# A change to a kernel

A Trainium2 kernel in raw Bass. Each change is traced through the code before it is run; then its result is given, and at the end why.

## The inputs

From the reference program:

~~~python
D_MODEL = 2048
BATCH = 1
SEQ = 256
DEPTH = 1
CHUNK = 64
N_MIXERS = 4
CONV_KERNEL = 31
LN_EPS = 1e-5
RWKV_HEAD_DIM = 64
RWKV_HEADS = D_MODEL // RWKV_HEAD_DIM
DECAY_LORA = 96
AAA_LORA = 96
GATE_LORA = 256
GN_EPS = 64e-5
SHORT_KERNEL = 3
FOX_HEAD_DIM = 128
FOX_HEADS = D_MODEL // FOX_HEAD_DIM
Q_BLOCK = 128
D_FF = 4 * D_MODEL
RMS_EPS = 1e-6
D_MIX = D_MODEL
D_POOL = D_MIX // 2
POOL_WINDOWS = (2, 4, 8, 16)
N_POOL_GROUPS = len(POOL_WINDOWS)
POOL_GROUP = D_POOL // N_POOL_GROUPS
D_ATTN = D_MIX - D_POOL
N_HEADS = 8
HEAD_DIM = D_ATTN // N_HEADS
IDX_HEADS = 16
IDX_DIM = 64
INDEXER_SCALE = (IDX_HEADS * IDX_DIM) ** -0.5
MAX_TOPK = 256
N_BUCKETS = 32
MAX_DISTANCE = 128
PEER_HEADS = 8
PEER_KEYS = 128
N_EXPERTS = PEER_KEYS * PEER_KEYS
PEER_QDIM = 256
PEER_HALF = PEER_QDIM // 2
PEER_TOPK = 16
PEER_CHUNK = 128
ALPHA = (2 * DEPTH) ** 0.25
BETA = (8 * DEPTH) ** -0.25
NEG_INF = -1e30
D_IN = sum(SPLIT_SIZES)
_drawn_inputs = setup_inputs
def setup_inputs(seed=0):
    out = dict(first_inputs(seed))
    for name, value in second_inputs(seed + 1).items():
        if name != "x":
            out[name + "_2"] = value
    return out
def setup_inputs(seed=0):
    import zlib
    import numpy as np
    out = dict(_drawn_inputs(seed))
    spreads = {}
    factors = {'norm1_g': 3.041,
     'cc_b_in': 3.117,
     'cc_ln_g': 2.944,
     'cc_ln_b': 3.298,
     'ln2_b_2': 2.79,
     'norm2_g': 3.358,
     'cc_dw_b': 3.354,
     'cc_b_out': 3.996}
    for name, (base, spread) in spreads.items():
        noise = np.random.default_rng([zlib.crc32(name.encode()), seed]).standard_normal(out[name].shape)
        drawn = base * np.exp(spread * noise) if base else spread * noise
        out[name] = __import__('jax').numpy.asarray(drawn.astype(out[name].dtype))
    for name, factor in factors.items():
        out[name] = (out[name] * factor).astype(out[name].dtype)
    return out
~~~

## The kernel

This version passes the check below. Parts that the changes do not touch are left out, as marked.

~~~python
from contextlib import ExitStack
import concourse.bass as bass
from concourse import mybir
F32 = mybir.dt.float32
F32R = mybir.dt.float32r
U32 = mybir.dt.uint32
ACT = mybir.ActivationFunctionType
ALU = mybir.AluOpType
AX = mybir.AxisListType.X
P = 128
TOK = 256
NT = TOK // P
D = 2048
KT = D // P
D_FF = 4 * D
TAPS = 31
PAD = TAPS - 1
PE_TAPS, LAST_TAPS = 2, 11
CONV_STEPS = 2 * (TAPS - PE_TAPS + 2)
LAST_STEPS = 2 * (TAPS - LAST_TAPS + 1)
LN_EPS, RMS_EPS = 1e-5, 1e-6
ALPHA = 2 ** 0.25
HEADS = 8
IDX_HEADS = 16
IDX_DIM = 64
IDX_SCALE = (IDX_HEADS * IDX_DIM) ** -0.5
TOPK = 64
NEG = -1e30
TAKEN = -3e38
WINDOWS = (2, 4, 8, 16)
BUCKETS = 32
PEER_HEADS = 8
PEER_TOPK = 16
KEYS = 128
SLOTS = PEER_HEADS * PEER_TOPK
RING = 8
DENSE = 1472
CUTS = (0, 512, 1024, DENSE)
PIECES = len(CUTS) - 1
EARLY = CUTS[2]
REST = D - DENSE
V_SLOTS = 4
G_IN, G_OUT, G_MLP, G_PROJ, G_MIX, G_QRY, G_END = 0, 8, 12, 44, 54, 58, 62
SUBS = 8
PARTS = 4
PART = TOK // 2 // PARTS
HALF = SLOTS // 2
SHARE = HALF // PARTS
# ... lines 49 to 56 stand in the diff
C_ID, C_ONE, C_IOTA, C_CAUSAL, C_CNT, C_HOT, C_ALPHA, C_END = 0, 128, 256, 384, 896, 1920, 2304, 2432
V_N1, V_N2, V_FIN, V_BV, V_BG, V_DWB, V_LNG, V_LNB, V_BOUT, V_L1G, V_L1B, V_PSC, V_END = (
    0, 16, 32, 48, 64, 80, 96, 112, 128, 144, 160, 176, 184)
PROJ_ORDER = (8, 9, 0, 1, 4, 5, 2, 3, 6, 7)
CHOSEN = ((0, 0, 0), (1, 0, 0), (0, 0, 1), (1, 0, 1), (0, 1), (0, 2), (0, 3), (1, 1), (1, 2), (1, 3))
SCORED = ((0, 0, 0), (1, 0, 0), (0, 0, 1), (1, 0, 1), (0, 1), (1, 1), (0, 2), (1, 2), (0, 3), (1, 3))
def build(nc, a, out):
    with ExitStack() as ctx:
        def sem(name):
            return ctx.enter_context(nc.semaphore(name))
        def at(name, offset, shape, dtype=F32):
            return nc.alloc_sbuf_tensor_at(name, [shape[0], *shape[1:]], dtype, offset=offset)
        KB = 1024
        base = (nc.sbuf_base + 63) // 64 * 64
        o_x, o_t, o_ah, o_al = base, base + 16 * KB, base + 32 * KB, base + 48 * KB
        o_raw, o_hi, o_lo = base + 64 * KB, base + 96 * KB, base + 112 * KB
        o_z = base + 128 * KB
        o_c = o_z + 64 * KB
        X = at("X", o_x, [P, KT, TOK])
        T = at("T", o_t, [P, KT, TOK])
        fold = T[:, KT - 4:KT]
        A = at("A", o_ah, [P, 2, KT, TOK], F32R)
        assert o_al == o_ah + KT * TOK * 4
        A_hi, A_lo = A[:, 0], A[:, 1]
        raw = at("raw", o_raw, [P, 4, 4, 512])
        w_hi = at("w_hi", o_hi, [P, 4, 2, 512], F32R)
        w_lo = at("w_lo", o_lo, [P, 4, 2, 512], F32R)
        cst = at("cst", o_c, [P, C_END])
        o = o_c + C_END * 4
        VT = at("VT", o, [P, V_END]); o += V_END * 4
        dwT = at("dwT", o, [P, KT, 32]); o += KT * 32 * 4
        mean_sb = at("mean_sb", o, [P, TOK]); o += TOK * 4
        root = at("root", o, [P, TOK]); o += TOK * 4
        rstd = at("rstd", o, [P, TOK]); o += TOK * 4
        rb = at("rb", o, [BUCKETS, HEADS]); o += 64
        warm = at("warm", o, [P, 8]); o += 64
        assert o <= nc.sbuf_usable_end, (o, nc.sbuf_usable_end)
        ident = cst[:, C_ID:C_ID + P]
        ones = cst[:, C_ONE:C_ONE + P]
        alpha_id = cst[:, C_ALPHA:C_ALPHA + P]
        xnat = at("xnat", o_z + 16 * KB, [P, NT, D])
        xsc = at("xsc", o_z + 32 * KB, [P, NT, D])
        dwn = at("dwn", o_z + 56 * KB, [P, D // 4])
        vrow = at("vrow", o_al + 8 * KB, [P, 2, P])
        rbB = at("rbB", o_z + 44 * KB, [BUCKETS, HEADS, P])
        xstat = at("xstat", o_al + 13 * KB, [P, NT, 8])
        brow = at("brow", o_z + 32 * KB, [P, HEADS, 384])
# ... lines 104 to 157 left out
        ering = at("ering", o, [P, 2, RING], U32); o += 64
# ... lines 159 to 163 left out
        pick = at("pick", o, [P, PARTS, P]); o += 2 * KB
# ... lines 165 to 167 left out
        member = at("member", o, [P, PARTS]); o += 64
        stack = at("stack", o, [P, PART]); o += 128
        eid_half = at("eid_half", o, [P, HALF]); o += 256
        eidf = eid_half[:, 0:32]
        part_eid = at("part_eid", o, [P, HALF], U32); o += 256
        part_gate = at("part_gate", o_z + 16 * KB - 1536, [P, PARTS, PARTS, SHARE])
# ... lines 174 to 176 left out
        rows_split = at("rows_split", o_hi, [P, RING // 2, D])
        rows_act = at("rows_act", o_ah, [P, RING // 2, D])
        rows_raw = at("rows_raw", o_raw, [P, RING // 2, D])
        def row(t, j):
            if j < RING // 2:
                return rows_split[:, j, :]
            return (rows_raw if t else rows_act)[:, j - RING // 2, :]
        part_row = {**{f"s{j}": rows_split[:, j, :] for j in range(4)}, **{f"r{j}": rows_raw[:, j, :] for j in range(4)},
                    "x1": at("row_x1", o_z + 40 * KB, [P, D])[:], "x2": at("row_x2", o_z + 56 * KB, [P, D])[:],
                    "x3": at("row_x3", o_z + 16 * KB, [P, D])[:], "x4": at("row_x4", o_z + 24 * KB, [P, D])[:]}
        def last_use(name):
            return TOK // 2 + HALF + max(n for n, used in enumerate(PART_ROWS) if used == name)
        wmat = at("wmat", base, [P, NT * PARTS, KEYS, PART])
# ... lines 190 to 197 left out
        vrows = at("vrows", o_z + 16 * KB, [P, RING, REST])
        assert RING * REST * 4 <= 18 * KB
# ... lines 200 to 239 left out
        subk_in, subT_ps, subT_ok, hn_ps, hn_ok = sems("subk_in", "subT_ps", "subT_ok", "hn_ps", "hn_ok")
        key_ps, key_ok, gcen_ok, gexp_ok, eid_ok = sems(
            "key_ps", "key_ok", "gcen_ok", "gexp_ok", "eid_ok")
        row_in = sems(*[f"row_in{j}" for j in range(RING)])
        row_used, ering_ok, gelu_ok, coef_ok = sems("row_used", "ering_ok", "gelu_ok", "coef_ok")
        keyT_ps, keyT_ok, coefT_ps, coefT_ok, oh_ok, quad_ps, mat_ok = sems(
            "keyT_ps", "keyT_ok", "coefT_ps", "coefT_ok", "oh_ok", "quad_ps", "mat_ok")
# ... lines 247 to 275 left out
        def _(sp):
# ... lines 277 to 293 left out
            with sp.Fori(1, G_OUT) as g:
# ... lines 295 to 297 left out
            with sp.Fori(0, 4) as g:
                for c in range(4):
                    chunk(c, w_co, g, g + G_OUT)
            with sp.Fori(0, 4) as q:
                for part, view in enumerate((w_1, w_2)):
                    with sp.Fori(0, 4) as g:
# ... lines 304 to 309 left out
            with sp.Fori(0, 4) as g:
# ... lines 311 to 325 left out
            sp.wait_ge(row_used, RING + TOK // 2 + HALF + 3 * SHARE)
            value_rows(0, 0)
            sp.wait_ge(row_used, RING + NT * SLOTS)
            for i in range(1, V_SLOTS):
                value_rows(i, i)
            with sp.Fori(1, KEYS // V_SLOTS) as r:
# ... lines 332 to 344 left out
        def _(pool):
            def low_weights(first, end):
                with pool.Fori(first, end) as G:
# ... lines 348 to 351 left out
            def centred_and_summed():
                pool.wait_ge(n_meansb["lnc"], 1)
                for first, end in ((0, 4), (4, 8), (8, 12), (12, 14)):
                    if first == 12:
                        pool.wait_ge(conv_step, 7 * CONV_STEPS)
                    nc.gpsimd.tensor_tensor(Z[:, first:end, :], Z[:, first:end, :],
                                            mean_sb[:].unsqueeze(1).broadcast_to([P, end - first, TOK]), ALU.add
                                            ).then_inc(n_cent["lnc"], 1)
                for n, (first, end, other) in enumerate(((0, 4, 4), (0, 4, 8), (0, 2, 2), (0, 1, 1))):
                    pool.wait_ge(n_sq["lnc"], min(n + 2, 3))
                    pool.wait_ge(n_cent["lnc"], 4 + n)
                    nc.gpsimd.tensor_tensor(T[:, first:end, :], T[:, first:end, :], T[:, other:other + end - first, :], ALU.add
# ... lines 364 to 367 left out
            def gather(table, t, first, n):
                with pool.Fori(0, n // (2 * RING)) as r:
                    for half in range(2):
                        nc.gpsimd.tensor_copy(ering[:, half, :],
                                              eid[:, t, bass.ds((2 * r + half) * RING + first % SLOTS, RING)]
                                              ).then_inc(ering_ok, 1)
                        pool.wait_ge(ering_ok, 2 * r + (half + 1 + first // RING))
                        for j in range(RING):
                            pool.wait_ge(row_used, (2 * r + half) * RING + (first + j + 1))
# ... lines 377 to 389 left out
            for n, name in enumerate(PART_ROWS):
                N = SLOTS + HALF + n
                half = N // RING % 2
                if n % RING == 0:
                    nc.gpsimd.tensor_copy(ering[:, half, :], part_eid[:, n:n + RING]).then_inc(ering_ok, 1)
                    pool.wait_ge(ering_ok, N // RING + 1)
                if name == "x3":
                    pool.wait_ge(alpha_ps, 1)
                    pool.wait_ge(rest_ok, 1)
                if name == "x4":
                    pool.wait_ge(alpha_ps, 2)
                before = [m for m in range(n) if PART_ROWS[m] == name]
                pool.wait_ge(row_used, RING + max([N - RING] + [SLOTS + HALF + m for m in before]) + 1)
                pool.indirect_dma_start(part_row[name], None, a["peer_u"][0],
                                        bass.IndirectOffsetOnAxis(ering[:, half, n % RING:n % RING + 1], 0)
                                        ).then_inc(row_in[n % RING], 16)
            def value_gathers(Q, u, t):
                N = Q + NT * SLOTS // RING
                for j in (2 * u, 2 * u + 1):
                    pool.wait_ge(row_used, N * RING + (j + 1))
                    pool.sem_inc(passed, 1)
                nc.gpsimd.tensor_copy(vring[:, u, :],
                                      eid[:, t, bass.ds((Q - t * (SLOTS // RING)) * RING + 2 * u, 2)]
# ... lines 413 to 419 left out
            pool.wait_ge(row_used, RING + NT * SLOTS)
# ... lines 421 to 423 left out
            half = SLOTS // RING
            for t in range(NT):
                with pool.Fori(1 if t == 0 else half, half * (t + 1)) as Q:
# ... lines 427 to 429 left out
        def _(pe):
# ... lines 431 to 456 left out
            def groups(hi, lo, G0, n, ready, base=0, step=1, order=(0, 1, 2, 3), hooks={}, both=None):
                if n == 1:
                    return group(hi, lo, G0, ready, base, step, order, hooks, both)
                with pe.Fori(0, n) as g:
# ... lines 461 to 525 left out
            with pe.Fori(1, 7) as g:
# ... lines 527 to 554 left out
            with pe.Fori(1, 4) as q:
# ... lines 556 to 684 left out
            def tokens_turned(first):
                for r in range(first, first + 4):
                    if r >= 4:
                        pe.wait_ge(hn_ok, r - 3)
# ... lines 689 to 702 left out
            def second_head():
                pe.wait_ge(bank_free[3], G_QRY + 2)
                pe.wait_ge(hn_ok, 8)
# ... lines 706 to 762 left out
                for k in range(2):
                    last = nc.tensor.transpose(misc[t][:, k * P:(k + 1) * P], eijs[:, t, k, :], ident)
                last.then_inc(keyT_ps, 1)
            acc = ((bank[0], bank[1], misc[0]), (bank[2], bank[3], misc[1]))
            def turn_weights():
                pe.wait_ge(coef_ok, 1)
                nc.tensor.transpose(misc[2][:, 0:P], coef[:, 0, :], ident).then_inc(coefT_ps, 1)
            def alpha_tokens(t):
                for c in range(PIECES):
                    last = nc.tensor.matmul(acc[t][c][:, 0:CUTS[c + 1] - CUTS[c]], alpha_id,
                                            hnat[:, t, CUTS[c]:CUTS[c + 1]], start=True, stop=False)
                last.then_inc(alpha_ps, 1)
            def part_tokens(q):
                for c in range(4):
                    pe.wait_ge(hn_ok, 9 + max(4 * q + c - 1, 0))
                    nc.tensor.matmul((bank[2], misc[1])[c % 2][:], pick[:, q, :], hnat[:, 1, 512 * c:512 * c + 512],
                                     start=True, stop=True).then_inc(hn_ps, 1)
            def to_parts(src, at_col, n):
                pe.wait_ge(half_ok, n)
                for q in range(PARTS):
                    last = nc.tensor.matmul(bank[3][:, at_col + q * HALF:at_col + (q + 1) * HALF], pick[:, q, :], src,
                                            start=True, stop=True)
                last.then_inc(half_ps, 1)
            def part_weights(q):
                pe.wait_ge(coef_ok, 3 + q)
                pe.wait_ge(mat_ok, 2 + min(TOK // 2 // 4 + q * PART // 4, EARLY_STEPS + 1))
                nc.tensor.matmul(misc[2][:, 0:PART], coef[:, 1, :], ident[:, q * PART:(q + 1) * PART], start=True, stop=False)
                nc.tensor.matmul(misc[2][:, 0:PART], part_coef[:], stack[:], start=False, stop=True).then_inc(coefT_ps, 1)
            def quads(first, rounds):
                with pe.Fori(first, first + rounds) as r:
                    for h in range(2):
                        q = 2 * r + h
                        if 2 * first < EARLY_STEPS:
                            pe.wait_ge(oh_ok, 13 * q + 13)
                        else:
                            pe.wait_ge(oh_ok, 5 * q + (8 * EARLY_STEPS + 5))
                        pe.wait_ge(mat_ok, q + 1)
                        for i in range(4):
                            last = nc.tensor.matmul(misc[2 + h][:, i * P:(i + 1) * P], hot[:, h, 1, i, :],
                                                    hot[:, h, 0, i, :], start=True, stop=True)
                        last.then_inc(quad_ps, 1)
            for m in range(4):
                pe.wait_ge(bank_free[m], G_END + 1)
            turn_keys(0)
            part_tokens(0)
            pe.wait_ge(key_neg_ok, 1)
            alpha_tokens(0)
# ... lines 810 to 835 stand in the diff
                cols = slice(CUTS[c], CUTS[c + 1])
                vh, vl = v_hi[u % 2][:, cols], v_lo[:, u, cols]
                dst = acc[t][c][:, 0:CUTS[c + 1] - CUTS[c]]
                gh, gl = g_hi[:, u % 2, t, :], g_lo[:, u % 2, t, :]
                nc.tensor.matmul(dst, gh, vh, start=False, stop=False)
                nc.tensor.matmul(dst, gh, vl, start=False, stop=False)
                return nc.tensor.matmul(dst, gl, vh, start=False, stop=stop)
            def value_products(R, keys):
                for u in keys:
                    pe.wait_ge(glo_ok, 4 * R + (u + 1))
                    pe.wait_ge(vlo_ok, 4 * R + (u + 1))
                    for c in range(PIECES):
                        for t in range(NT):
                            last = products(u, c, t)
                        last.then_inc(piece_used, 1)
            with pe.Fori(0, KEYS // 4 - 1) as R:
                value_products(R, range(4))
            value_products(KEYS // 4 - 1, range(3))
            pe.wait_ge(glo_ok, KEYS)
            pe.wait_ge(vlo_ok, KEYS)
            for t in range(NT):
                for c in range(PIECES):
                    products(3, c, t, stop=True).then_inc(mixed_ok, 1)
        @block.scalar
        def _(act):
            def round_sub(G, s, raw_count):
                act.wait_ge(raw_in[s // 2], raw_count)
                if s >= 4:
                    act.wait_ge(sub_used, G * 7 + (s - 3))
                elif s == 3:
                    if not (isinstance(G, int) and G == 0):
                        act.wait_ge(bank_done[3], G)
                elif not (isinstance(G, int) and G == 0):
                    act.wait_ge(sub_used, G * 7 + (s - 2))
                nc.scalar.copy(w_hi[:, s % 4], raw[:, s // 2, 2 * (s % 2):2 * (s % 2) + 2, :]).then_inc(hi_done, 1)
            def ahead(G, now, then, last=False, middle=None, first=3):
                for s in range(first, SUBS):
                    round_sub(G, s, now)
                if middle:
                    middle()
                if not last:
                    for s in range(3):
                        round_sub(G + 1, s, then)
            def landed(G):
                return (G + 9) * 16
            def squares(n, src, first, end):
                nc.scalar.activation(T[:, first:end, :], src[:, first:end, :], ACT.Square).then_inc(n_sq[n], 1)
# ... lines 883 to 963 left out
            with act.Fori(1, 7) as g:
# ... lines 965 to 987 left out
            for c, (first, end) in enumerate(CHUNKS):
                act.wait_ge(n_out["lnc"], c + 1)
                for k in range(first, end):
                    nc.scalar.activation(T[:, k, :], Z[:, k, :], ACT.Silu, bias=VT[:, V_LNB + k:V_LNB + k + 1],
                                         scale=VT[:, V_LNG + k:V_LNG + k + 1]).then_inc(silu_ok, 1)
                act.wait_ge(silu_ok, end)
                nc.scalar.copy(B_hi[:, first:end, :], T[:, first:end, :]).then_inc(n_hi["lnc"], 1)
# ... lines 995 to 1020 left out
            def mlp_out(q):
                with act.Fori(0, 4) as g:
# ... lines 1023 to 1028 left out
            with act.Fori(1, 3) as q:
# ... lines 1030 to 1107 left out
            with act.Fori(G_MIX, G_QRY - 1) as G:
# ... lines 1109 to 1128 left out
            def head_scores(h):
                for t in range(NT):
                    act.wait_ge(key_ps, SCORED.index((t, 0, h)) + 1)
                    scores(misc[2 * h + t], t, 2 * h, 2)
            def group_scores(g):
                for t in range(NT):
                    act.wait_ge(key_ps, SCORED.index((t, g)) + 1)
                    scores(misc[2 * (g % 2) + t], t, 4 * g, 4)
            def tokens_out(first):
                for r in range(first, first + 4):
                    act.wait_ge(hn_ps, r + 1)
                    nc.scalar.copy(hnat[:, r // 4, 512 * (r % 4):512 * (r % 4) + 512], misc[r % 4][:]).then_inc(hn_ok, 1)
            query_out(0, 0)
            query_out(0, 1)
            act.wait_ge(subT_ps, 1)
            nc.scalar.copy(subT[:], misc[3][:, 0:2 * P].rearrange("p (i k) -> p i k", i=2)).then_inc(subT_ok, 1)
            head_scores(0)
            query_out(0, 2)
            tokens_out(0)
            query_out(0, 3)
            tokens_out(4)
            head_scores(1)
            for g in range(1, 4):
                if g > 1:
                    group_scores(g - 1)
                for m in range(4):
                    query_out(g, m)
            group_scores(3)
            def hot_quad(t, r, h):
                q, first = 2 * r + (h + 32 * t), 8 * r + 4 * h
                act.wait_ge(quad_ps, q + 1)
                act.sem_inc(passed, 1)
                for k in range(2):
                    for i in range(4):
                        nc.scalar.activation(hot[:, h, k, i, :], cst[:, C_IOTA:C_IOTA + KEYS], ACT.Abs,
                                             bias=neg_key[:, k, bass.ds(first + i, 1)]).then_inc(oh_ok, 1)
                act.wait_ge(oh_ok, 13 * q + 8)
                act.sem_inc(passed, 1)
                nc.scalar.activation(hot[:, h], hot[:, h], ACT.Relu, bias=cst[:, C_IOTA + 1:C_IOTA + 2], scale=-2.0
                                     ).then_inc(oh_ok, 1)
                act.wait_ge(oh_ok, 13 * q + 9)
                act.sem_inc(passed, 1)
                for i in range(4):
                    nc.scalar.activation(hot[:, h, 0, i, :], hot[:, h, 0, i, :], ACT.Copy,
                                         scale=coefT[:, t, bass.ds(first + i, 1)]).then_inc(oh_ok, 1)
            def weights_out(t, q, r, h):
                act.wait_ge(quad_ps, 2 * r + (h + 8 * q + 32 * t + 3))
# ... lines 1176 to 1187 stand in the diff
                act.wait_ge(row_used, RING + SLOTS * t + end)
                nc.scalar.activation(gelu[:, t, first:end], dots[:, t, first:end], ACT.Gelu).then_inc(gelu_ok, 1)
            def part_gelu(q):
                weigh(1, HALF + q * SHARE, HALF + (q + 1) * SHARE)
            def part_coefT(q):
                act.wait_ge(coefT_ps, 2 + q)
                nc.scalar.copy(coefT[:, 1, q * PART:(q + 1) * PART], misc[2][:, 0:PART]).then_inc(coefT_ok, 1)
            def part_tokens_out(q):
                for c in range(4):
                    act.wait_ge(hn_ps, 8 + 4 * q + c + 1)
                    nc.scalar.copy(hpart[q % 2][:, 512 * c:512 * c + 512], (bank[2], misc[1])[c % 2][:]).then_inc(hn_ok, 1)
            def keys_out(t):
                act.wait_ge(keyT_ps, t + 1)
                nc.scalar.mul(neg_key[:], misc[t][:, 0:2 * P].rearrange("p (s n) -> p s n", s=2), -1.0).then_inc(key_neg_ok, 1)
                if t:
                    nc.scalar.copy(keyT[:], misc[t][:, 0:2 * P].rearrange("p (s n) -> p s n", s=2)).then_inc(keyT_ok, 1)
                act.wait_ge(key_neg_ok, t + 1)
            def soft(t):
                act.wait_ge(gcen_ok, t + 1)
                nc.scalar.activation(gate[:, t, :], gate[:, t, :], ACT.Exp).then_inc(gexp_ok, 1)
            def value_high(R, u, cols):
                if cols.start == 0:
                    act.wait_ge(part_in[u], 16 * R + 32)
                    act.wait_ge(piece_used, 12 * R + (3 * u + 2))
                nc.scalar.copy(v_hi[u % 2][:, cols], v_raw[:, u, cols]).then_inc(vhi_ok, 1)
            def weights_high(R, u):
                act.wait_ge(piece_used, 12 * R + (3 * u + 3))
                nc.scalar.copy(g_hi[:, u % 2].rearrange("p t (q n) -> p (t q) n", q=PARTS),
                               wmat[:, :, bass.ds(4 * R + u, 1), :].rearrange("p t o n -> p t (o n)")).then_inc(ghi_ok, 1)
            act.wait_ge(eid_ok, CHOSEN.index((0, 3)) + 1)
            nc.scalar.copy(pick[:].rearrange("p q (b n) -> p q b n", b=PARTS), ident.rearrange("p (q n) -> p q n", q=PARTS)
                           .unsqueeze(2).broadcast_to([P, PARTS, PARTS, PART])).then_inc(hn_ok, 1)
            part_tokens_out(0)
            soft(0)
            keys_out(0)
            weigh(0, 0, SLOTS)
            act.wait_ge(coefT_ps, 1)
            nc.scalar.copy(coefT[:, 0, :], misc[2][:, 0:P]).then_inc(coefT_ok, 1)
            act.sem_inc(mat_ok, 2)
            act.wait_ge(coefT_ok, 1)
            for h in range(2):
                hot_quad(0, 0, h)
            for q in range(3):
# ... lines 1231 to 1245 stand in the diff
                part_quads(1, q, False)
            part_gelu(2)
            early, late = slice(0, EARLY), slice(EARLY, DENSE)
            act.wait_ge(row_used, RING + last_use("x2") + 1)
# ... lines 1250 to 1261 stand in the diff
            weights_high(0, 0)
            for u in range(1, 4):
                value_high(0, u, early)
                weights_high(0, u)
                value_high(0, u, late)
            act.wait_ge(coefT_ps, 2 + PARTS)
            nc.scalar.copy(coef[:, 1, :], misc[3][:, 0:P]).then_inc(coefT_ok, 1)
            with act.Fori(1, KEYS // 4) as R:
                for u in range(4):
                    value_high(R, u, early)
                    weights_high(R, u)
                    value_high(R, u, late)
            load_table(ACT.Sqrt, 5)
            for t in range(NT):
                act.wait_ge(var_ok, t + 1)
                nc.scalar.activation(fstat[:, t, 3:4], fstat[:, t, 2:3], ACT.Sqrt).then_inc(rt_ok, 1)
        @block.vector
        def _(dve):
            step = Steps(dve, dve_step)
            V = nc.vector
            def over_tiles(tile, n):
                return tile.unsqueeze(1).broadcast_to([P, n, tile.shape[1]])
            def normalise(n, src, sums, pair, scaled, low):
                def less_rest(c):
                    first, end = CHUNKS[c]
                    tiles = src[:, first:end, :]
                    step(V.tensor_tensor(tiles, tiles, over_tiles(pair[:, 0, :], end - first), ALU.add))
                dve.wait_ge(n_meansb[n], 3)
                less_rest(0)
                dve.wait_ge(n_var[n], 1)
                V.scalar_tensor_tensor(rstd[:], sums[:, 0:TOK], LN_EPS, pair[:, 1, :], ALU.add, ALU.subtract
                                       ).then_inc(n_eps[n], 1)
                less_rest(1)
                dve.wait_ge(n_root[n], 1)
                step(V.reciprocal(rstd[:], root[:]))
                scaled(0)
                scaled(1)
                for c in range(2, len(CHUNKS)):
                    less_rest(c)
                    low(c - 2)
                    scaled(c)
                for c in range(len(CHUNKS) - 2, len(CHUNKS)):
                    low(c)
            def reciprocal_root(n, ps, eps, done):
                dve.wait_ge(done, 1)
                V.tensor_scalar(rstd[:], ps[:, 0:TOK], eps, None, ALU.add).then_inc(n_eps[n], 1)
                dve.wait_ge(n_root[n], 1)
                step(V.reciprocal(rstd[:], root[:]))
            def low_part(n, c, src, hi, lo):
                first, end = CHUNKS[c]
                dve.wait_ge(n_hi[n], c + 1)
                V.tensor_tensor(lo[:, first:end, :], src[:, first:end, :], hi[:, first:end, :].bitcast(F32), ALU.subtract
                                ).then_inc(n_op[n], (end - first) // 2)
# ... lines 1315 to 1331 left out
            dve.sem_inc(row_used, RING)
            V.memset(warm[:], 1.0).then_inc(warm_xeps_ok, 1)
            step(V.memset(upad[:, :, 0:PAD], 0.0), hold=False)
            for c in range(4):
                dve.wait_ge(part_in[c], 16)
                x1 = xnat[:, 1, 512 * c:512 * c + 512]
                V.tensor_tensor_reduce(out=T[:, 8 + 2 * c:10 + 2 * c, :].rearrange("p k n -> p (k n)"), in0=x1, in1=x1, scale=1.0,
# ... lines 1339 to 1401 left out
            with dve.Fori(0, 6) as g:
# ... lines 1403 to 1407 left out
            def conv_scaled(c):
                first, end = CHUNKS[c]
                V.tensor_tensor(Z[:, first:end, :], Z[:, first:end, :], over_tiles(rstd[:], end - first),
# ... lines 1411 to 1607 left out
            def mix_scaled(c):
                first, end = CHUNKS[c]
                step(V.tensor_tensor(X[:, first:end, :], X[:, first:end, :], over_tiles(rstd[:], end - first), ALU.mult))
                for k in range(first, end):
# ... lines 1612 to 1662 left out
            rounds = SLOTS // RING
            def expert_dots(t, first, n):
                for r in range(first, first + n):
                    N = r + t * rounds
                    for j in range(RING):
                        dve.wait_ge(row_in[j], 16 * N + 16)
                        V.tensor_tensor_reduce(out=row(t, j), in0=row(t, j), in1=hnat[:, t, :], scale=1.0,
                                               scalar=0.0, op0=ALU.mult, op1=ALU.add,
                                               accum_out=dots[:, t, r * RING + j:r * RING + j + 1]
                                               ).then_inc(row_used, 1)
            iota = cst[:, C_IOTA:C_IOTA + KEYS]
            def part_dots(q, first, n):
                dve.wait_ge(hn_ok, 9 + 4 * (q + 1))
                for i in range(q * SHARE + first, q * SHARE + first + n):
                    N = SLOTS + HALF + i
                    dve.wait_ge(row_in[i % RING], 16 * (N // RING) + 16)
                    V.tensor_tensor_reduce(out=part_row[PART_ROWS[i]], in0=part_row[PART_ROWS[i]], in1=hpart[q % 2][:],
                                           scale=1.0, scalar=0.0, op0=ALU.mult, op1=ALU.add,
                                           accum_out=dots[:, 1, HALF + i:HALF + i + 1]).then_inc(row_used, 1)
            def membership():
                step(V.tensor_reduce(member[:], ident.rearrange("p (b n) -> p b n", b=PARTS), AX, ALU.add), hold=False)
                step(V.tensor_reduce(stack[:], ident.rearrange("p (b n) -> p n b", b=PARTS), AX, ALU.add), hold=False)
                step(V.memset(coef[:, 1, HALF:SLOTS], 0.0), hold=False)
                step(V.memset(part_coef[:], 0.0))
                V.tensor_scalar(rest[:], hnat[:, :, DENSE:D], ALPHA, None, ALU.mult).then_inc(rest_ok, 1)
            def experts_to_parts():
                step(V.scalar_tensor_tensor(eid_half[:], eijs[:, 1, 0, HALF:SLOTS], float(KEYS), eijs[:, 1, 1, HALF:SLOTS],
                                            ALU.mult, ALU.add))
                dve.sem_inc(half_ok, 1)
            def of_members(col):
                return V.tensor_tensor(part_gate[:], bank[3][:, col:col + 256].rearrange("p (q b s) -> p q b s", q=PARTS, b=PARTS),
                                       member[:].unsqueeze(1).unsqueeze(3).broadcast_to([P, PARTS, PARTS, SHARE]), ALU.mult)
            def experts_in_parts():
                dve.wait_ge(half_ps, 1)
                step(of_members(0))
                step(V.tensor_reduce(eid_half[:].rearrange("p (q s) -> p q s", q=PARTS),
                                     part_gate[:].rearrange("p q b s -> p q s b"), AX, ALU.add))
                V.tensor_copy(part_eid[:], eid_half[:]).then_inc(eid_ok, 1)
            def gates_in_parts():
                dve.wait_ge(half_ps, 2)
                step(of_members(256))
                dve.sem_inc(half_ok, 1)
            def one_hots(r):
                for h in range(2):
                    q = 2 * r + (h + 32)
                    dve.wait_ge(quad_ps, q + 1)
                    V.tensor_tensor(hot[:, h, 1], iota.unsqueeze(1).broadcast_to([P, 4, KEYS]),
                                    keyT[:, 1, bass.ds(8 * r + 4 * h, 4)].unsqueeze(2)
                                    .broadcast_to([P, 4, KEYS]), ALU.is_equal).then_inc(oh_ok, 1)
                    for i in range(4):
                        V.tensor_scalar(hot[:, h, 0, i, :], iota,
                                        keyT[:, 0, bass.ds(8 * r + (4 * h + i), 1)],
                                        coefT[:, 1, bass.ds(8 * r + (4 * h + i), 1)],
                                        ALU.is_equal, ALU.mult).then_inc(oh_ok, 1)
# ... lines 1717 to 1719 left out
            def part_coefficients(q):
                dve.wait_ge(gelu_ok, 3 + q)
                dve.wait_ge(coefT_ps, 1 + q)
                mine = slice(HALF + q * SHARE, HALF + (q + 1) * SHARE)
                V.tensor_tensor(part_coef[:, HALF:SLOTS].rearrange("p (b s) -> p b s", b=PARTS), part_gate[:, q],
                                gelu[:, 1, mine].unsqueeze(1).broadcast_to([P, PARTS, SHARE]), ALU.mult).then_inc(coef_ok, 1)
            def value_low(R, u):
                dve.wait_ge(vhi_ok, 8 * R + (2 * u + 2))
                V.tensor_tensor(v_lo[:, u], v_raw[:, u], v_hi[u % 2][:].bitcast(F32),
                                ALU.subtract).then_inc(vlo_ok, 1)
            def weights_low(R, u):
                dve.wait_ge(ghi_ok, 4 * R + (u + 1))
                V.tensor_tensor(g_lo[:, u % 2].rearrange("p t (q n) -> p (t q) n", q=PARTS),
                                wmat[:, :, bass.ds(4 * R + u, 1), :].rearrange("p t o n -> p t (o n)"),
                                g_hi[:, u % 2].bitcast(F32).rearrange("p t (q n) -> p (t q) n", q=PARTS),
                                ALU.subtract).then_inc(glo_ok, 1)
            def gathered(R, t, u):
                N = R + NT * rounds
                for j in (2 * u, 2 * u + 1):
                    dve.wait_ge(row_in[j], 16 * N + 16)
                    dve.wait_ge(row_used, N * RING + (RING + j))
                    V.scalar_tensor_tensor(rest[:, t, :], vrows[:, j, :],
                                           coef[:, t, bass.ds((R - t * rounds) * RING + j, 1)],
                                           rest[:, t, :], ALU.mult, ALU.add).then_inc(row_used, 1)
            choose(0, 0, 0)
            choose(1, 0, 0)
            choose(0, 0, 1)
            dve.wait_ge(hn_ok, 8)
            expert_dots(0, 0, 1)
            choose(1, 0, 1)
            expert_dots(0, 1, 1)
            choose(0, 1)
            expert_dots(0, 2, 2)
            choose(0, 2)
            expert_dots(0, 4, 3)
            choose(0, 3)
            dve.sem_inc(gcen_ok, 1)
            expert_dots(0, 7, 5)
            choose(1, 1)
            expert_dots(0, 12, 4)
            gates(0)
            expert_dots(1, 0, 1)
            coefficients(0, SLOTS)
            expert_dots(1, 1, 1)
            choose(1, 2)
            expert_dots(1, 2, 2)
            choose(1, 3)
            dve.sem_inc(gcen_ok, 1)
            experts_to_parts()
            membership()
            expert_dots(1, 4, 1)
            experts_in_parts()
# ... lines 1772 to 1799 stand in the diff
            weights_low(0, 0)
            gathered(0, 0, 0)
            for u in range(1, 4):
                weights_low(0, u)
                value_low(0, u)
                gathered(0, 0, u)
            for t in range(NT):
                dve.wait_ge(coefT_ok, 1 + (PARTS + 1) * t)
                with dve.Fori(t * rounds if t else 1, (t + 1) * rounds) as R:
                    for u in range(4):
                        weights_low(R, u)
                        value_low(R, u)
                        gathered(R, t, u)
            def norm_stats(t):
                f = fstat[:, t, :]
                for c in range(2):
                    cols = slice(c * REST % 512, REST if c else REST % 512)
                    step(V.bn_stats(bn[:, t, PIECES + c, :], rest[:, t, cols]), hold=False)
                for c in range(PIECES):
                    dve.wait_ge(mixed_ok, PIECES * t + c + 1)
                    step(V.bn_stats(bn[:, t, c, :], acc[t][c][:, 0:CUTS[c + 1] - CUTS[c]]), hold=c == PIECES - 1)
                step(V.bn_aggr(f[:, 0:2], bn[:, t]))
                V.tensor_scalar(f[:, 2:3], f[:, 1:2], LN_EPS, None, ALU.add).then_inc(var_ok, 1)
            acc = ((bank[0], bank[1], misc[0]), (bank[2], bank[3], misc[1]))
            def norm_out(t, half):
                f = fstat[:, t, :]
                if half == 0:
                    dve.wait_ge(rt_ok, t + 1)
                    step(V.reciprocal(f[:, 4:5], f[:, 3:4]))
                for c in range(2 * half, 2 * half + 2):
                    cols = slice(CUTS[c], CUTS[c + 1]) if c < PIECES else slice(DENSE, D)
                    src = acc[t][c][:, 0:cols.stop - cols.start] if c < PIECES else rest[:, t, :]
                    step(V.scalar_tensor_tensor(y[:, t, cols], src, f[:, 0:1], gb[0][:, cols], ALU.subtract, ALU.mult),
                         hold=c % 2)
                cols = slice(half * D // 2, (half + 1) * D // 2)
                V.scalar_tensor_tensor(y[:, t, cols], y[:, t, cols], f[:, 4:5], gb[1][:, cols],
                                       ALU.mult, ALU.add).then_inc(y_ok, 1)
            dve.wait_ge(row_used, (NT + 2) * (SLOTS // RING) * RING + RING)
            norm_stats(0)
            norm_stats(1)
            dve.wait_ge(gb_in, 32)
            for t in range(NT):
                for half in range(2):
                    norm_out(t, half)
def shape_table():
    import numpy as np
    t = np.zeros((P, C_END), np.float32)
# ... lines 1847 to 1886 left out
~~~

## The check

Each version is built for the chip and then run in the instruction-level simulator with its race detector on. The run must end, and the outputs must be finite and agree with the reference within bounds. A version can fail by a data race, a semaphore race, a deadlock, NaN or inf, wrong values, a read of memory that it has not written, or a refusal by the build. The simulator fills memory that was never written with NaN and refuses most reads of bytes that still belong to an earlier tile. The race detector takes semaphore waits and drains, with what follows from them, as order. Queue order serves between TensorE's matmuls and transposes, except in the row-tile case below; on another engine it does not order a compute instruction's write after an earlier compute instruction's read, whatever the distance. It also counts as data races, when nothing orders them, two engines on one PSUM bank and 32-partition quadrant, reads included; two matmuls from different row tiles of one tiling mode into one bank and quadrant; and two Pool instructions in which different Q7 cores both read or both write the same 16 partitions, the cores being counted from each operand's start partition. A wait on an engine's compute instruction covers its earlier compute instructions. Most reads of SBUF or PSUM bytes last written under another tensor's name are refused, padding included.

## Change 1, to the kernel above

~~~diff
--- before.py
+++ after.py
@@ -49,8 +49,8 @@
 PART_ROWS = ("s0 s1 s2 s3 r0 r1 r2 r3 " * 2
              + "s0 s1 s2 s3 x1 x2 r2 r3 " * 2
              + "s0 s1 s2 s3 x1 x2 x3 s0 s1 s2 s3 x1 x2 x3 x4 s0 "
-             + "s1 s2 s3 x1 x2 x3 x4 s0 s1 s2 s3 x1 x3 x4 s0 s1").split()
-EARLY_STEPS = TOK // 2 // 4 + 2 * PART // 4
+             + "s1 s2 s3 x1 x2 x3 x4 s0 s1 s2 s3 x1 x3 x4 s2 s3").split()
+EARLY_STEPS = TOK // 2 // 4 + 2 * PART // 4 + 4
 SHIFT_TILES = 12
 TO_MEAN = -KT / SHIFT_TILES
 CHUNKS = ((0, 2), (2, 4), (4, 8), (8, 12), (12, 16))
@@ -810,26 +810,28 @@
             turn_weights()
             quads(0, 8)
             to_parts(eid_half[:], 0, 1)
-            quads(8, 8)
+            quads(8, 6)
             to_parts(gate[:, 1, HALF:SLOTS], 256, 2)
-            pe.wait_ge(hn_ok, 13)
+            part_tokens(1)
+            quads(14, 2)
+            pe.wait_ge(hn_ok, 9 + 4 * 2)
             turn_keys(1)
             pe.wait_ge(keyT_ok, 1)
-            part_tokens(1)
             for q in range(2):
-                part_weights(q)
                 part_tokens(2 + q)
                 if q:
                     pe.wait_ge(half_ok, 3)
                     pe.wait_ge(hn_ok, 9 + 4 * PARTS)
                     alpha_tokens(1)
+                part_weights(q)
                 quads(16 + 4 * q, 4)
             part_weights(2)
             pe.wait_ge(coefT_ok, PARTS)
-            quads(24, 1)
+            quads(24, 2)
+            quads(26, 1)
             part_weights(3)
             pe.wait_ge(coefT_ok, 1 + PARTS)
-            quads(25, 7)
+            quads(27, 5)
             pe.wait_ge(mat_ok, 2 + 2 * SLOTS // 4)
             nc.tensor.transpose(misc[3][:, 0:P], coefT[:, 1, :], ident).then_inc(coefT_ps, 1)
             def products(u, c, t, stop=False):
@@ -1176,12 +1178,12 @@
                 act.sem_inc(passed, 1)
                 nc.scalar.copy(wmat[:, t * PARTS + q, :, bass.ds(8 * r + 4 * h, 4)].rearrange("p i n -> p n i"),
                                misc[2 + h][:].rearrange("p (n i) -> p n i", n=4)).then_inc(mat_ok, 1)
-            def part_quads(t, q, more):
-                with act.Fori(0, 4 if more else 3) as r:
+            def part_quads(t, q, more, first=0, end=None):
+                with act.Fori(first, end or (4 if more else 3)) as r:
                     for h in range(2):
                         weights_out(t, q, r, h)
                         hot_quad(t, r + (4 * q + 1), h)
-                if not more:
+                if not more and not end:
                     for h in range(2):
                         weights_out(t, q, 3, h)
             def weigh(t, first, end):
@@ -1231,15 +1233,16 @@
                 part_quads(0, q, True)
             soft(1)
             load_table(ACT.Gelu, 4)
-            part_quads(0, 3, False)
-            keys_out(1)
-            weigh(1, 0, HALF)
+            part_quads(0, 3, False, end=2)
             act.wait_ge(eid_ok, len(CHOSEN))
             part_tokens_out(1)
+            weigh(1, 0, HALF)
+            part_quads(0, 3, False, first=2)
+            keys_out(1)
             for q in range(2):
                 part_gelu(q)
+                part_tokens_out(2 + q)
                 part_coefT(q)
-                part_tokens_out(2 + q)
                 act.wait_ge(coefT_ok, 2 + q)
                 for h in range(2):
                     hot_quad(1, 4 * q, h)
@@ -1250,12 +1253,18 @@
             value_high(0, 0, early)
             value_high(0, 0, late)
             part_coefT(2)
+            act.wait_ge(coefT_ok, PARTS)
+            for h in range(2):
+                hot_quad(1, 8, h)
+            act.wait_ge(row_used, RING + last_use("s1") + 1)
+            part_quads(1, 2, False, end=1)
             part_gelu(3)
-            for h in range(2):
-                weights_out(1, 2, 0, h)
+            for r in range(1, 3):
+                for h in range(2):
+                    weights_out(1, 2, r, h)
             part_coefT(3)
             for q in range(2, 4):
-                with act.Fori(1 if q == 2 else 0, 4) as r:
+                with act.Fori(3 if q == 2 else 0, 4) as r:
                     for h in range(2):
                         weights_out(1, q, r, h)
             act.wait_ge(mat_ok, 2 + 2 * SLOTS // 4)
@@ -1772,28 +1781,31 @@
             expert_dots(1, 5, 3)
             gates(1)
             dve.sem_inc(half_ok, 1)
-            part_dots(0, 0, SHARE)
+            part_dots(0, 0, SHARE - 2)
+            gates_in_parts()
+            part_dots(0, SHARE - 2, 2)
             coefficients(1, HALF)
-            part_dots(1, 0, 2)
-            gates_in_parts()
+            part_dots(1, 0, 1)
             part_coefficients(0)
-            part_dots(1, 2, SHARE - 2)
-            part_dots(2, 0, 7)
+            part_dots(1, 1, SHARE - 1)
+            part_dots(2, 0, 6)
             part_coefficients(1)
-            part_dots(2, 7, SHARE - 7)
-            part_dots(3, 0, SHARE - 2)
+            part_dots(2, 6, SHARE - 6)
+            part_dots(3, 0, 11)
             part_coefficients(2)
+            part_dots(3, 11, SHARE - 13)
             value_low(0, 0)
             part_dots(3, SHARE - 2, 2)
             dve.wait_ge(keyT_ok, 1)
             dve.wait_ge(coefT_ok, PARTS)
+            dve.wait_ge(oh_ok, 13 * EARLY_STEPS)
             with dve.Fori(EARLY_STEPS // 2 - 16, EARLY_STEPS // 2 - 15) as r:
                 one_hots(r)
             part_coefficients(3)
-            with dve.Fori(EARLY_STEPS // 2 - 15, EARLY_STEPS // 2 - 12) as r:
+            with dve.Fori(EARLY_STEPS // 2 - 15, 3 * PART // RING) as r:
                 one_hots(r)
             dve.wait_ge(coefT_ok, 1 + PARTS)
-            with dve.Fori(EARLY_STEPS // 2 - 12, 16) as r:
+            with dve.Fori(3 * PART // RING, 16) as r:
                 one_hots(r)
             dve.wait_ge(rest_ok, 1)
             dve.wait_ge(coef_ok, 2 + PARTS)
~~~

### Trace

**Step 1. Hunks in order.**
- Constants: `PART_ROWS` entries 62 and 63 go from `s0 s1` to `s2 s3`. `EARLY_STEPS` goes from 32+16 = 48 to 52 (PART = 32, SHARE = 16, HALF = 64).
- PE: `quads(8, 8)` splits into `quads(8, 6)` and `quads(14, 2)`. `part_tokens(1)` (bank[2], misc[1]) moves before `turn_keys(1)` (misc[1]), which now waits `hn_ok` 17. In the loop `part_weights(q)` (misc[2]) moves after `part_tokens` and `alpha_tokens(1)`. The tail becomes `quads(24,2)`, `quads(26,1)`, `part_weights(3)`, `quads(27,5)`.
- ACT `part_quads`: gains `first` and `end`.
- ACT middle: `part_tokens_out(1)` and `weigh(1, 0, HALF)` come before the last hot quads of token tile 0. `part_tokens_out(2+q)` comes before `part_coefT(q)`.
- ACT tail: four more hot steps (48 to 51), and early writes to `wmat` block 6 guarded by `last_use("s1")`.
- DVE: `gates_in_parts` and the `part_coefficients` calls are re-timed, a wait `oh_ok` 13*52 is added, and the `one_hots` ranges change.

**Step 2. Rows against `wmat`.** `wmat` starts at base with 16 KB per block (128*32*4). Block 6 is o_hi, which is s0 and s1; block 7 is s2 and s3; blocks 4 and 5 are r0 to r3. New list: entry 55 is s0, 56 is s1, 57 s2, 58 s3, 62 s2, 63 s3. `last_use("s1")` is 128+64+56 = 248, so ACT waits `row_used` 8+248+1 = 257. DVE counts one per dot in order, so 257 covers entries 55 and 56, and no later gather writes s0 or s1. Block 7 is written only after `part_gelu(3)`, which waits 8+128+128 = 264, meaning all 64 entries. Both blocks are covered.

Does the gather of entry 62 race with the dot of entry 57? N = 254; `before` contains 57, so Pool waits 8 + max(246, 249) + 1 = 258, the count after entry 57. Entry 63 waits 259, after entry 58. Neither overwrites a live row.

**Step 3. Hot-step counts.** ACT tile 0: `hot_quad(0,0)` gives steps 0 and 1, q = 0..2 reach r = 12 (step 25), `end=2` adds steps 26 to 29, and `first=2` adds 30 and 31, then `weights_out(0,3,3,h)`. `not more and not end` skips that tail in the first call only. Tile 1: q = 0, 1 give steps 32 to 47; `hot_quad(1, 8, h)` gives 48, 49; `end=1` gives 50, 51. The total is 52, or 676 increments of `oh_ok`.

PE: `quads(24,2)` has 48 < 52, so step 51 waits 13*51+13 = 676. `quads(26,1)` has 52 not < 52, so step 52 waits 260+416+5 = 681 = 676+5. The two formulas join.

Can DVE increments satisfy an ACT-phase wait? `dve.wait_ge(oh_ok, 13 * EARLY_STEPS)` holds DVE until all 676 have arrived. That rules out a mixed count.

**Step 4. PE and ACT around tile 0's end.** Could `quads(8,6)` with the early `half_ok` 2 wait form a cycle? PE finishes step 27, then `to_parts` waits for DVE's `gates(1)`. That needs `soft(1)`, which ACT reaches after `weights_out` of step 23 and hot step 25, both served by PE steps up to 23. So the wait ends. ACT's steps 28 and 29 wait `quad_ps` 29 and 30; `weights_out` waits step+3 for its own step, so the count starts two up and these name steps 26 and 27, already issued.

`part_tokens(1)`: c = 0..3 wait `hn_ok` 12, 13, 14, 15. `part_tokens_out(0)` brought the count to 13, and `part_tokens_out(1)` supplies 14 onward while waiting `hn_ps` 13 to 16. They alternate without blocking. ACT then does `weigh` (`row_used` 200, dots already issued by DVE before `gates(1)`), steps 28 to 31 with `quads(14,2)`, and `keys_out(1)`.

misc[1]: `turn_keys(1)` follows `hn_ok` 17, the last copy of `part_tokens_out(1)`. `part_tokens(2)` follows `pe.wait_ge(keyT_ok, 1)`, whose copy is ACT's second read of misc[1]. No bank conflict.

`neg_key`: overwritten in `keys_out(1)`; step 31's Relu waits `oh_ok` 13*31+8, so the Abs reads are complete.

**Step 5. Early `hpart[1]` write.** The address of `hpart` is left out. Which orders were lost? `eid_ok` 10 is still waited on, and `hn_ps` 13 now follows `half_ok` 2, hence all of `expert_dots(1)` and `gates(1)`. Among what is no longer earlier is the read of `eijs[:,1]` by `turn_keys(1)`. Nothing printed places these together.
For `part_tokens_out(2)`, `hpart[0]` follows `part_gelu(0)` at `row_used` 216, after entry 15; for 3, `part_gelu(1)` at 232, after entry 31. Those are safe.

**Step 6. The q loop.** q = 0: PE `part_tokens(2)` needs ACT's `part_tokens_out(2)`, which now precedes `part_coefT(0)`; the matching order on both sides avoids a cycle. `part_weights(0)` waits `coef_ok` 3 and `mat_ok` 34 (steps 0 to 31 copied out). DVE's `part_coefficients(0)` needs `gelu_ok` 3, i.e. entry 15, before entry 16's dot. `part_dots(1,0,1)` needs `hn_ok` 17, already met.
q = 1: `alpha_tokens(1)` waits `half_ok` 3 (bank[3] read) and `hn_ok` 25 (bank[2], misc[1] copied out). ACT reaches 25 after `part_gelu(1)`, entry 31; DVE reaches it without needing `alpha_ps` 2, since x4 first appears at entry 46. `part_weights(1)` waits `mat_ok` 42, steps up to 39, all copied by ACT's q = 0. DVE's `part_coefficients(1)` sits after entry 37 and needs `gelu_ok` 4 and `coefT_ps` 2. All satisfied.

`gates_in_parts` earlier: half_ps 2 does not depend on any part dot, and `part_gate` is rewritten only after `experts_in_parts`' stepped reduce.

**Step 7. Tail.** ACT: `part_gelu(2)` (entry 47), value_high(0,0), `part_coefT(2)` on `coefT_ps` 4. PE's `part_weights(2)` needs `coef_ok` 5 and `mat_ok` 50. DVE gives 5 after entry 58, with gelu 5 present. `coefT_ok` 4 then frees ACT's step 48, columns 64 to 71, and PE's misc[2].

ACT `end=1`: `weights_out` of step 48 waits `quad_ps` 51, hot step 50 the same, then 49 and 51. DVE reaches entry 56 before `part_coefficients(2)`, so wait 257 cannot hang. `part_gelu(3)` needs entry 63; DVE passes `value_low(0,0)` with `vhi_ok` 2, already produced.

DVE r = 10: steps 52 and 53, columns 80 to 87 of `coefT[:,1]`, in part 2 (64 to 95); `quad_ps` 53 means step 50 done. ACT writes out steps 50 to 53 with r = 1, 2. PE `part_weights(3)` waits `coef_ok` 6 and `mat_ok` 2+min(56,53) = 55, steps 0 to 52 copied, so misc[2] is free. `coefT_ps` 5 lets ACT run `part_coefT(3)`, columns 96 to 127, disjoint from DVE's r = 11 reads of 88 to 95. `coefT_ok` 5 releases r = 12..15 and `quads(27,5)`, steps 54 to 63. ACT's `Fori(3, 4)` takes 54 and 55, then q = 3; `mat_ok` ends at 66, as the last waits need.

**Step 8. Weighing.** No cycle, count mismatch or uncovered bank was found. The Trainium skill's PSUM page asks for guarding by bank and quadrant; misc[1], misc[2] and bank[3] each have a wait for the last reader. The riskiest new access is the early write of `wmat` block 6 over s0 and s1, closed by `act.wait_ge(row_used, RING + last_use("s1") + 1)` with the renamed last rows. The unseen place of `hpart[1]` leaves some doubt. The forecast is a pass.

Verdict before the run: it passes the check (chance of passing: 82 in 100).

### Result

The version passed the check. It also gave the right result on a Trainium2 chip.

## Why change 1 passed

A near version failed with a semaphore race:

~~~text
SemaphoreRace: Activation (I-11377) waits for semaphore $237 oh_ok >= 671, which can be met by Activation (I-11359) (incremented it to 660), Activation (I-11360) (incremented it to 661), Activation (I-11361) (incremented it to 662), Activation (I-11362) (incremented it to 663), Activation (I-11368) (incremented it to 664), Activation (I-11369) (incremented it to 665), Activation (I-11370) (incremented it to 666), Activation (I-11371) (incremented it to 667), Activation (I-11372) (incremented it to 668), Activation (I-11373) (incremented it to 669), Activation (I-11374) (incremented it to 670), Activation (I-11375) (incremented it to 671) and also by Activation (I-11359) (incremented it to 66 [cut]
~~~

From that version to this one:

~~~diff
--- before.py
+++ after.py
@@ -1799,4 +1799,5 @@
             dve.wait_ge(keyT_ok, 1)
             dve.wait_ge(coefT_ok, PARTS)
+            dve.wait_ge(oh_ok, 13 * EARLY_STEPS)
             with dve.Fori(EARLY_STEPS // 2 - 16, EARLY_STEPS // 2 - 15) as r:
                 one_hots(r)
~~~

The weak place is `oh_ok`, which the scalar engine raises by 13 per step and the vector engine by 5. The change sets `EARLY_STEPS` to 52 and puts scalar steps 48 to 51 after `part_coefT(2)`. Before, steps up to 47 stood ahead of that copy on the scalar queue, so `dve.wait_ge(coefT_ok, PARTS)` covered them; by the check's rule, a wait on an engine's compute instruction covers its earlier compute instructions. It does not cover the four new steps.

The vector engine's step 52 otherwise needs `quad_ps` 53, reached when step 50's matmuls finish, while step 51 may still be raising the count. The line that closes this is `dve.wait_ge(oh_ok, 13 * EARLY_STEPS)`: no vector increment before 676.

The near version lacks only that line. Its message names a scalar wait for 671 = 13*51+8, the wait before step 51's Relu. The set it prints is step 50's last four increments (660 to 663) and step 51's eight Abs (664 to 671). The rival set is cut; likely it holds `one_hots` increments of step 52. The rule behind the message: where every increment is 1, as on `oh_ok` here, an increment that a wait did not count must be ordered after that wait or after the increments that it counted.

The rows under `wmat` hold too: block 6 waits for 257, past entries 55 and 56.

The trace in hindsight. The forecast was right. Step 3 decided it: it asked whether vector increments could meet a scalar-phase wait and closed that with the line the near version lacks. Its 676 and 681 recount.

Step 7 is false in "frees ACT's step 48, columns 64 to 71": step 48 takes columns 64 to 67 and step 49 takes 68 to 71. The conclusion stands, since part 2 covers 64 to 95.

Step 5 left open the place of `hpart[1]`, whose address is in left-out lines; the pass settles that doubt for the simulator, and the separate chip run gave right values.

To carry over. When steps that raise a semaphore shared by two engines move past the instruction whose semaphore handed it over, check that the second engine's increments are still ordered after the first one's waits on that semaphore, or after the increments that those waits count.
